# A change to a kernel

A Trainium2 kernel in raw Bass. Each change is traced through the code before it is run; then its result is given, and at the end why.

## The inputs

From the reference program:

~~~python
D_MODEL = 1024
BATCH = 1
SEQ = 1024
DEPTH = 1
RET_HEADS = 4
RET_HEAD_DIM = D_MODEL // 2 // RET_HEADS
RET_WIDTH = RET_HEADS * RET_HEAD_DIM
RET_CHUNK = 128
DN_HEADS = 4
DN_HEAD_DIM = D_MODEL // 2 // DN_HEADS
DN_WIDTH = DN_HEADS * DN_HEAD_DIM
DN_CHUNK = 64
CONV_WIDTH = 4
ROPE_THETA = 10000.0
N_GROUPS = 4
EXPERTS_PER_GROUP = 8
N_EXPERTS = N_GROUPS * EXPERTS_PER_GROUP
TOP_K = 2
D_EXPERT = D_MODEL // 2
N_MOD = 6
NORM_EPS = 1e-6
IN_COLS = 4 * RET_WIDTH + 4 * DN_WIDTH + 2 * DN_HEADS
GRID_W = 64
NA_HEAD_DIM = 64
NA_WIDTH = D_MODEL // 2
NA_HEADS = NA_WIDTH // NA_HEAD_DIM
NA_KH = 8
NA_KW = 16
GLA_HEADS = 4
GLA_VAL_WIDTH = D_MODEL - NA_WIDTH
GLA_DV = GLA_VAL_WIDTH // GLA_HEADS
GLA_DK = GLA_DV // 2
GLA_KEY_WIDTH = GLA_HEADS * GLA_DK
GLA_GATE_RANK = 16
GLA_GATE_NORM = 16.0
GLA_CHUNK = 64
D_MIX = NA_WIDTH + GLA_VAL_WIDTH
D_FF = 4 * D_MODEL
D_IN = sum(IN_SPLITS)
EPS = 1e-6
_drawn_inputs = setup_inputs
def setup_inputs(seed=0):
    out = dict(first_inputs(seed))
    for name, value in second_inputs(seed + 1).items():
        if name != "x":
            out[name + "_2"] = value
    return out
def setup_inputs(seed=0):
    import zlib
    import numpy as np
    out = dict(_drawn_inputs(seed))
    spreads = {}
    factors = {'dn_norm_w': 3.976,
     'norm2_w': 2.831,
     'b_group': 3.707,
     'b_expert': 5.624,
     'final_norm_w': 4.217,
     'ln_mix_g_2': 3.141,
     'na_rpb_2': 143.125,
     'gla_gate_bias_fwd_2': 4.309,
     'gla_gate_bias_bwd_2': 4.503,
     'gla_norm_g_2': 20.675,
     'ln_ff_g_2': 10.845,
     'ln_final_g_2': 21.625}
    for name, (base, spread) in spreads.items():
        noise = np.random.default_rng([zlib.crc32(name.encode()), seed]).standard_normal(out[name].shape)
        drawn = base * np.exp(spread * noise) if base else spread * noise
        out[name] = __import__('jax').numpy.asarray(drawn.astype(out[name].dtype))
    for name, factor in factors.items():
        out[name] = (out[name] * factor).astype(out[name].dtype)
    return out
~~~

## The kernel

This version passes the check below. Parts that the changes do not touch are left out, as marked.

~~~python
import itertools
import math
from collections import namedtuple
from contextlib import ExitStack
import numpy as np
import concourse.bass as bass
from concourse import mybir
F32 = mybir.dt.float32
I32 = mybir.dt.int32
U32 = mybir.dt.uint32
ALU = mybir.AluOpType
ACT = mybir.ActivationFunctionType
# ... lines 13 to 15 left out
T = 1024
# ... lines 17 to 26 left out
GROUPS, PER_GROUP = 4, 8
NE = GROUPS * PER_GROUP
DE = D // 2
FULLS = 2 * T // (P // 2 + 1)
BLOCKS = FULLS + NE // 2
# ... lines 32 to 43 left out
EARLY_AT, TABLES_AT, A_AT, N_AT, U_AT = 3584, 11136, 11904, 11904 + 32 * KB, 11904 + 64 * KB
def shape_constants():
# ... lines 46 to 51 left out
    c["ones"] = np.ones((P, P))
# ... lines 53 to 61 left out
    c["window"] = np.where((k >= start) & (k < start + KW), 0.0, NEG)
# ... lines 63 to 65 left out
    c["ret_mask"] = np.concatenate([np.where(i[None, :] >= j, g ** -(j + 1.0), 0.0) * DH ** -0.5 for g in gamma], 1)
# ... lines 67 to 78 left out
        m.inc = (sem, step)
# ... lines 80 to 83 left out
    def up(self):
        self.made += 1
        return Mark(self.sem, self.made * self.step, self.step)
    def now(self):
        return Mark(self.sem, self.made * self.step, self.step)
    def __call__(self, n):
        return Mark(self.sem, (self.base + n) * self.step, self.step)
class Program:
# ... lines 92 to 94 left out
        self.V, self.A, self.G = self.flag("vector_order"), self.flag("scalar_order"), self.flag("gpsimd_order")
        self.barrier = Signal(nc.alloc_semaphore("barrier"), "barrier")
    def flag(self, name, step=1, new=False):
        if name not in self.signals:
            was = None if new else next((x for x in self.spare[step] if x.name == name), None) or (self.spare[step][0] if self.spare[step] else None)
            if was is None:
                self.count += 1
                self.signals[name] = Signal(self.nc.alloc_semaphore(f"{name}_{self.count}"), name, step, alone=new)
# ... lines 103 to 106 left out
    def on(self, names, loads="", gathers="", way=""):
        names, loads, gathers = names.split(), loads.split(), gathers.split()
        made = [self.flag(n + way) for n in names] + [self.flag(n + way, 16) for n in loads] + [self.flag(n + way, 16, new=True) for n in gathers]
        return namedtuple("Signals", names + loads + gathers)(*made)
    def retire(self, signals):
        for signal in signals:
            self.signals.pop(signal.name)
            if not signal.alone:
                self.spare[signal.step].append(signal)
# ... lines 116 to 164 left out
def transposes(k, bank, src, n=4):
# ... lines 166 to 173 left out
Front = namedtuple("Front", "x xn scrap ss acc ring cT pos posf ang cnt red cos sin w qkvg mod gate1")
RING = 3
# ... lines 176 to 184 left out
def front(k, b, hT, affine, affine_rows, cols, gate2, ret_s, wz):
    s = k.on("acc_zero c_silu ada_step columns_made columns_out affine_ready squared eps_added rstd xn_ready turned_0 turned_1 half_0_out half_1_out projected "
# ... lines 187 to 195 left out
    k.retire(s)
# ... lines 197 to 243 left out
def front_ada_vector(k, s, b, q):
    v, j = k.nc.vector, q // NK
    n, loads = (q, 1) if q < NK else ((q - NK) % RING, (q - NK) // RING + 2)
    v.wait_ge(*(s.wa_0, s.wa_1, s.wa_2, s.wa_3, s.wa_4, s.wa_5, s.wa_6, s.wa_7)[n](loads))
# ... lines 248 to 253 left out
def front_vector(k, s, b, hT, affine, affine_rows, cols, gate2):
    v, V = k.nc.vector, k.V
# ... lines 256 to 260 left out
    v.wait_ge(*s.columns_made(1))
    v.tensor_copy(b.mod[:, 0:2 * NK], k.bank[0][:, 0:2 * NK]).then_inc(*s.columns_out.up().inc)
    v.wait_ge(*s.columns_out(1))
# ... lines 264 to 306 left out
def front_turned_scalar(k, s, hT, affine, i):
    a = k.nc.scalar
    a.wait_ge(*s.turned_0(i + 1))
    for f in range(4):
        src = k.bank[4 + 2 * (i % 2)][:, f * P:(f + 1) * P]
        a.activation(hT[:, f, i * P:(i + 1) * P], src, ACT.Identity, scale=affine[:, 0, f:f + 1], bias=affine[:, 1, f:f + 1]).then_inc(*s.half_0_out.up().inc)
def front_squares_scalar(k, s, b, i):
# ... lines 314 to 317 left out
    a.activation(b.scrap[:, :], b.x[:, i, :], ACT.Square, scale=D ** -0.5, accum_out=b.ss[:, i:i + 1]).then_inc(*s.squared.up().inc)
def front_rows_scalar(k, s, b, i):
# ... lines 320 to 323 left out
    a.activation(b.xn[i % 2][:, :], b.x[:, i, :], ACT.Copy, scale=b.ss[:, i:i + 1]).then_inc(*s.xn_ready.up().inc)
# ... lines 325 to 352 left out
def front_turn(k, s, b, i):
# ... lines 354 to 358 left out
    transposes(k, k.bank[4 + 2 * (i % 2)], b.xn[i % 2][:, 0:BANK]).then_inc(*s.turned_0.up().inc)
    transposes(k, k.bank[5 + 2 * (i % 2)], b.xn[i % 2][:, BANK:]).then_inc(*s.turned_1.up().inc)
def front_columns(k, b, bank, parts):
    for n, j in enumerate(parts):
        for f in range(NK):
            at = j * D + f * P
            t = k.nc.tensor.matmul(bank[:, n * NK + f:n * NK + f + 1], b.acc[:, at:at + P], k.c("ones")[:, 0:1], start=True, stop=True)
    return t
def front_tensor(k, s, b, hT):
# ... lines 368 to 371 left out
    front_columns(k, b, k.bank[0], (0, 1)).then_inc(*s.columns_made.up().inc)
    pe.wait_ge(*s.columns_out(1))
# ... lines 374 to 389 left out
def front_rest(k, s, b, n):
    pe = k.nc.tensor
    if n == 0:
        pe.wait_ge(*s.ada_step(3 * NK))
        front_columns(k, b, k.bank[4], (3, 4))
        for j in range(2 * NK):
            at = (3 + j // NK) * D + j % NK
            t = pe.matmul(k.bank[4][:, 2 * NK + j:2 * NK + j + 1], b.acc[:, at:at + D - j % NK:NK], k.c("ones")[:, 0:1], start=True, stop=True)
# ... lines 398 to 400 left out
    for at, bank in (((2 * D, 5), (2 * D + BANK, 6), (5 * D, 7)), ((5 * D + BANK, 4),))[n]:
        pe.matmul(k.bank[bank][:, :], k.c("ones"), b.acc[:, at:at + BANK], start=True, stop=True).then_inc(*s.rest_made.up().inc)
def rotary_vector(k, s, b):
    v, V = k.nc.vector, k.V
# ... lines 405 to 435 left out
def retention_signals(k):
    return k.on(RET, "wz_loaded", way="_ret")
# ... lines 438 to 440 left out
def retention(k, s, f, hT, retT, z, wz, zero, rpb_rows, conv_s, conv_b):
# ... lines 442 to 451 left out
    k.retire(s)
# ... lines 453 to 497 left out
    v, V = k.nc.vector, k.V
    gamma = [1.0 - 2.0 ** (-5.0 - h) for h in range(RH)]
    bank = k.bank[3 * n:3 * n + 3]
# ... lines 501 to 566 left out
def retention_scalar(k, s, b, f, retT, n):
    a = k.nc.scalar
    bank = k.bank[3 * n:3 * n + 3]
    for i in range(n, NT, 2):
# ... lines 571 to 578 left out
        a.activation(b.kw[n][:, :], b.o[n][:, :], ACT.Square, scale=DH ** -0.5).then_inc(*s.o_squared.up().inc)
# ... lines 580 to 587 left out
    bank = k.bank[3 * n:3 * n + 3]
# ... lines 589 to 651 left out
def delta_conv_signals(k):
    return k.on(CONV_SIGNALS, "w_0 w_1 w_ab_loaded taps_loaded a_log_loaded dt_loaded dn_norm_loaded bias_got bias_stored rpb_spread y_cleared", way="_conv")
# ... lines 654 to 666 left out
def delta_conv(k, s, b, hT, dtok, z, d, rpb_rows, bias_rows, zero, y_rows, ahead):
# ... lines 668 to 686 left out
    k.retire(s)
# ... lines 688 to 707 left out
def delta_conv_tensor(k, s, b, hT, d, ahead):
    pe = k.nc.tensor
    for n in range(12):
        channels_tensor(k, s, b.wbuf, hT, n, [s.raw_ready(2 * (n - 1))] if n >= 2 else [s.ab_taken(2)] if n else [],
                        {0: lambda: delta_gates_turn(k, s, b), LAST_CHANNELS: lambda: delta_conv_turn(k, s, b, LAST_CHANNELS - 1, ahead)}.get(n))
        if n == 1:
            pe.wait_ge(*s.g_ready(1))
            glf = d.gl[:, :, :].rearrange("p m h -> p (m h)")
            for j, table in enumerate(("until", "ones")):
# ... lines 717 to 747 left out
def delta_conv_scalar(k, s, b, dtok, d):
# ... lines 749 to 761 left out
    a.activation(u, u, ACT.Exp, scale=-1.0).then_inc(*A.up().inc)
# ... lines 763 to 791 left out
    v, V = k.nc.vector, k.V
# ... lines 793 to 881 left out
def delta_begin(k, hT, dtok, z, d, deltaT):
# ... lines 883 to 886 left out
    one, s = k.on("zeroed state_ready"), k.on(DELTA_SIGNALS, way="_0")
# ... lines 888 to 890 left out
def delta(k, dtok, z, d, deltaT, res_s, res_b, ahead):
    one, tiles, state = ahead.one, ahead.tiles, ahead.state
    s = [ahead.s] + [k.on(DELTA_SIGNALS, way=f"_{n}") for n in range(1, STREAMS)]
# ... lines 894 to 900 left out
    k.retire(one + sum(s, ()))
# ... lines 902 to 909 left out
    v, V = k.nc.vector, k.V
    bank = delta_banks(k, n)
# ... lines 912 to 975 left out
def delta_scalar(k, s, b, deltaT, n):
    a = k.nc.scalar
    bank = delta_banks(k, n)
    Y, vn, o, sq = b.eg, b.qT, b.B, b.at
    yield from pause(n * DELTA_LAG - AHEAD if n else 0)
    for c in range(NT // STREAMS):
# ... lines 982 to 1007 left out
        a.activation(sq, bank[0][:, :], ACT.Square, scale=DH ** -0.5).then_inc(*s.o_squared.up().inc)
# ... lines 1009 to 1048 left out
def delta_tensor(k, one, s, b, dtok, state, n):
    pe = k.nc.tensor
    bank = delta_banks(k, n)
    BM, U, X, Y, R, vn, o = (b.dec, b.kb), b.gb, b.qT, b.eg, b.kT, b.qT, b.B
    yield from pause(n * DELTA_LAG - AHEAD if n else 0)
    for c in range(NT // STREAMS):
# ... lines 1055 to 1060 left out
        pe.matmul(bank[0][:, :], k.c("ones"), b.gb, start=True, stop=True).then_inc(*s.g_summed.up().inc)
# ... lines 1062 to 1128 left out
Residual = namedtuple("Residual", "w x xn tmp ss gate1")
# ... lines 1130 to 1134 left out
def residual_signals(k):
    return k.on("out_made rows_gated x_added squared eps_added rstd xn_ready turned_0 turned_1 half_0_out half_1_out",
                "w_got_0 w_got_1 x_got_0 x_got_1 x_got_2 x_got_3 x_stored xn_stored_0 xn_stored_1", way="_res")
# ... lines 1138 to 1143 left out
def residual(k, s, b, retT, deltaT, hT, affine, x_out, xn_out, route_s, route_w):
    residual_sync(k, s, b, x_out, xn_out, route_s, route_w)
# ... lines 1146 to 1150 left out
    k.retire(s)
def residual_sync(k, s, b, x_out, xn_out, route_s, route_w):
# ... lines 1153 to 1156 left out
    route_load(k, route_s, route_w)
    for m in range(NT):
# ... lines 1159 to 1161 left out
        sy.dma_start(xn_out[m * P:(m + 1) * P, :], b.xn[m % 2][:, :]).then_inc(*(s.xn_stored_0, s.xn_stored_1)[m % 2].up().inc)
# ... lines 1163 to 1180 left out
def residual_turn(k, s, b, m):
# ... lines 1182 to 1185 left out
    transposes(k, k.bank[at], b.xn[m % 2][:, 0:BANK]).then_inc(*s.turned_0.up().inc)
    if m >= 2:
        pe.wait_ge(*s.half_1_out(4 * (m - 1)))
    transposes(k, k.bank[at + 1], b.xn[m % 2][:, BANK:]).then_inc(*s.turned_1.up().inc)
# ... lines 1190 to 1216 left out
def residual_scalar(k, s, b, hT, affine):
    a = k.nc.scalar
    for m in range(NT + 1):
        if m < NT:
            x, xn, ss = b.x[m][:, :], b.xn[m % 2][:, :], b.ss[:, m:m + 1]
# ... lines 1222 to 1225 left out
            a.activation(xn, x, ACT.Square, scale=D ** -0.5, accum_out=ss).then_inc(*s.squared.up().inc)
            a.wait_ge(*s.squared(m + 1))
            a.wait_ge(*s.rstd(m + 1))
            a.activation(xn, x, ACT.Copy, scale=ss).then_inc(*s.xn_ready.up().inc)
        if m:
            a.wait_ge(*s.turned_0(m))
            for f in range(4):
                src = k.bank[4 + 2 * ((m - 1) % 2)][:, f * P:(f + 1) * P]
                a.activation(hT[:, f, (m - 1) * P:m * P], src, ACT.Identity, scale=affine[:, 2, f:f + 1], bias=affine[:, 3, f:f + 1]).then_inc(*s.half_0_out.up().inc)
Route = namedtuple("Route", "wr br lg eq gp top ix ixf sel hot both a1 a2 a3 earlier cnt low left upto0 upto1 first lines whole blk ef place w2 row_of blk_of parts hp0 hp1 hb0 hb1 pos lT fresh")
# ... lines 1236 to 1242 stand in the diff
    sy.dma_start(b.w[:, :, 0:GROUPS], io["w_group"].rearrange("(k p) c -> p k c", p=P)).then_inc(*s.w_group_loaded.up().inc)
    sy.dma_start(b.w[:, :, GROUPS:], io["w_expert"].rearrange("(k p) c -> p k c", p=P)).then_inc(*s.w_expert_loaded.up().inc)
    sy.dma_start(b.b[:, 0:GROUPS], spread(io["b_group"], GROUPS)).then_inc(*s.b_group_loaded.up().inc)
    sy.dma_start(b.b[:, GROUPS:], spread(io["b_expert"], NE)).then_inc(*s.b_expert_loaded.up().inc)
def route(k, loads, weights, h2T, gates, where, tokens, experts):
    early, late = packed(k, "route", N_AT), packed(k, "route", N_AT + 144 * KB)
    b = Route(weights.w, weights.b, early("logits", NT, NL), early("eq", NT, NE), early("gp", NT, 8), early("top", NT, 8), early("ix", NT, 8, dt=U32),
              early("ixf", NT, 8), early("sel", NT, PER_GROUP), late("hot", 2, NT, NE), early("both", NT, NE), late("a1", NT), late("a2", NT), late("a3", NT),
              early("earlier", NT + 1, NE), early("cnt", NE, NT), early("low", NE), early("left", NE), early("upto0", 2, NE + 16), early("upto1", 2, NE + 16),
# ... lines 1252 to 1264 stand in the diff
        at += -at % 32
        made = k.at(f"{stage}_{name}", at, P, *shape, dt=dt)
        at += 4 * math.prod(shape)
        return made
    return area
def route_tensor(k, s, loads, b, h2T):
    pe = k.nc.tensor
    pe.wait_ge(*loads.w_group_loaded(1))
    pe.wait_ge(*loads.w_expert_loaded(1))
    thin_projection(k, b.wr, h2T, NL, 4).then_inc(*s.columns_made.up().inc)
    for m in range(NT):
        side = thin_side(m // 4, NL)
        pe.wait_ge(*s.columns_out(m // 4 + 1))
        t = pe.transpose(k.bank[6 * (m // 4)][:, m * NL:(m + 1) * NL], b.lT[side, m * P:(m + 1) * P], k.c("ident")[side, side])
    t.then_inc(*s.logits_made.up().inc)
    pe.wait_ge(*s.chosen_ready(1))
    flat = lambda ap: ap.rearrange("p m e -> p (m e)")
# ... lines 1282 to 1289 stand in the diff
            t = pe.matmul(k.bank[3][:, 0:BLOCKS], (b.hp0, b.hp1)[j][:, :], (b.hb0, b.hb1)[j][:, :], start=n + j == 0, stop=n + j == NT)
            t.then_inc(*s.places_read.up().inc)
def route_scalar(k, s, b):
    a = k.nc.scalar
    for h in range(2):
        side = thin_side(h, NL)
        a.wait_ge(*s.columns_made(1))
        a.activation(b.lT[side, h * BANK:(h + 1) * BANK], k.bank[4 + h][side, :], ACT.Copy).then_inc(*s.columns_out.up().inc)
    a.wait_ge(*s.group_shifted(1))
# ... lines 1299 to 1305 stand in the diff
    v.wait_ge(*V.now())
    picked = b.both[:, :, :].rearrange("p m (g e) -> p m g e", g=GROUPS)
    v.tensor_tensor(picked, lg[:, :, GROUPS:].rearrange("p m (g e) -> p m g e", g=GROUPS), wide(b.eq[:, :, 0:GROUPS], 3, PER_GROUP), ALU.mult).then_inc(*V.up().inc)
    v.wait_ge(*V.now())
    v.tensor_reduce(b.sel[:, :, :], picked.rearrange("p m g e -> p m e g"), AX.X, ALU.add).then_inc(*V.up().inc)
# ... lines 1311 to 1322 left out
    v.tensor_tensor(a2, top[:, :, 1:2].squeeze(2), top[:, :, 0:1].squeeze(2), ALU.subtract).then_inc(*s.ratio_ready.up().inc)
    v.wait_ge(*s.ratio_exp(1))
    v.scalar_tensor_tensor(a3, a2, 1.0, a1, ALU.add, ALU.mult).then_inc(*V.up().inc)
    v.wait_ge(*V.now())
    v.reciprocal(gates[:, :, 0:1].squeeze(2), a3).then_inc(*V.up().inc)
    v.wait_ge(*V.now())
    v.tensor_tensor(gates[:, :, 1:2].squeeze(2), gates[:, :, 0:1].squeeze(2), a2, ALU.mult).then_inc(*V.up().inc)
    for j in range(2):
        v.tensor_tensor(b.hot[:, j], wide(k.c("row")[:, 0:NE], 1, NT), ixf[:, :, j:j + 1].broadcast_to([P, NT, NE]), ALU.is_equal).then_inc(*V.up().inc)
    v.wait_ge(*V.now())
    v.tensor_tensor(b.both[:, :, :], b.hot[:, 0], b.hot[:, 1], ALU.add).then_inc(*V.up().inc)
    v.memset(b.earlier[:, 0, :], 0.0).then_inc(*V.up().inc)
    for n in range(NT):
# ... lines 1336 to 1342 stand in the diff
            at = 2 * n + j
            if at >= 2:
                v.wait_ge(*s.places_read(at - 1))
            v.tensor_scalar((b.hp0, b.hp1)[j][:, :], k.c("row"), b.row_of[:, n, j:j + 1], None, ALU.is_equal).then_inc(*V.up().inc)
            v.tensor_scalar((b.hb0, b.hb1)[j][:, :], k.c("row")[:, 0:BLOCKS], b.blk_of[:, n, j:j + 1], k.c("token")[:, n:n + 1],
                            ALU.is_equal, ALU.mult).then_inc(*s.places_ready.up().inc)
# ... lines 1349 to 1355 stand in the diff
    v.wait_ge(*s.logits_made(1))
    v.wait_ge(*loads.b_group_loaded(1))
    v.wait_ge(*loads.b_expert_loaded(1))
    for h in range(2):
        src = k.bank[6 * h][:, 4 * h * NL:4 * (h + 1) * NL].rearrange("p (m e) -> p m e", e=NL)
# ... lines 1361 to 1368 left out
    for n in range(NT):
        v.max_index(ix[:, n, :], top[:, n, :], gp[:, n, :]).then_inc(*V.up().inc)
    v.wait_ge(*V.now())
    v.tensor_copy(ixf[:, :, 0:1], ix[:, :, 0:1]).then_inc(*V.up().inc)
    v.tensor_tensor(gp[:, :, 0:GROUPS], gp[:, :, 0:GROUPS], top[:, :, 0:1].broadcast_to([P, NT, GROUPS]), ALU.subtract).then_inc(*s.group_shifted.up().inc)
# ... lines 1374 to 1380 stand in the diff
    v.tensor_scalar(b.low[:, :], rows, -float(P // 2), None, ALU.add).then_inc(*V.up().inc)
    v.memset(b.upto0[:, :, 0:16], 0.0).then_inc(*V.up().inc)
    v.memset(b.upto1[:, :, 0:16], 0.0).then_inc(*V.up().inc)
    v.wait_ge(*V.now())
    v.tensor_tensor(b.cnt[:, :, :], b.low[:, :].unsqueeze(2).broadcast_to([P, NE, NT]), wide(k.c("steps"), 1, NE), ALU.is_gt).then_inc(*V.up().inc)
# ... lines 1386 to 1394 left out
    v.tensor_copy(b.first[:, :, :], b.upto0[:, :, 16:]).then_inc(*V.up().inc)
    for n, d in enumerate((1, 2, 4, 8, 16)):
        src, dst = ((b.upto0, b.upto1), (b.upto1, b.upto0))[n % 2]
        v.wait_ge(*V.now())
        v.tensor_tensor(dst[:, :, 16:], src[:, :, 16:], src[:, :, 16 - d:16 - d + NE], ALU.add).then_inc(*V.up().inc)
# ... lines 1400 to 1405 stand in the diff
    v.wait_ge(*V.now())
# ... lines 1407 to 1415 stand in the diff
    v.tensor_tensor(b.fresh[:, :], b.ef[:, 1:SAME], b.ef[:, 0:SAME - 1], ALU.is_gt).then_inc(*V.up().inc)
    v.wait_ge(*V.now())
    v.scalar_tensor_tensor(b.fresh[:, :], b.ef[:, 1:SAME], float(NE), b.fresh[:, :], ALU.is_lt, ALU.mult).then_inc(*V.up().inc)
# ... lines 1419 to 1425 stand in the diff
    return known
def route_places_vector(k, s, b, where):
    v, V = k.nc.vector, k.V
    ranks = k.bank[1][:, 0:NT * NE].rearrange("p (m e) -> p m e", m=NT)
    in_full, in_half, place = b.lines[:, 0, :], b.lines[:, 1, :], b.place[:, :, :]
    v.tensor_scalar(in_half, b.first[:, 1, :], float(P // 2), float(FULLS * P), ALU.mult, ALU.add).then_inc(*V.up().inc)
# ... lines 1432 to 1448 left out
    v.tensor_copy(where[:, :, :], b.pos[:, :, :]).then_inc(*V.up().inc)
    v.wait_ge(*V.now())
    v.tensor_scalar(b.parts[:, 0], where[:, :, :], P - 1, None, ALU.bitwise_and).then_inc(*V.up().inc)
    v.tensor_scalar(b.parts[:, 1], where[:, :, :], 7, None, ALU.logical_shift_right).then_inc(*V.up().inc)
# ... lines 1453 to 1457 left out
ROWS_AHEAD = 6
SETS = 3
KNOWN = FULLS + NE + 3
SAME = 15
def experts_units():
    order = [(0, False), (1, False)]
    for g in range(NE // 2):
        order += [(FULLS + g, True), (g + 2, False)]
    order += [(g, False) for g in range(NE // 2 + 2, FULLS)]
# ... lines 1467 to 1471 left out
UNITS = experts_units()
UNIT_OF_LOAD = [u for u, (_, loads, _) in enumerate(UNITS) for _ in loads]
def experts_pass(k, scale, shift, tokens, experts, known, xn, ys, indices, begin_next):
    n_at = lambda kb: N_AT + kb * KB
    sets = [[k.at(f"e_w{j}_{n}", n_at(48 * n + 16 * j), P, NK, DE) for j in range(2)] + [k.at(f"e_w2_{n}", n_at(48 * n + 32), P, DE // P, D)] for n in range(SETS)]
    b = Experts(*([w[j] for w in sets] for j in range(3)), [k.at(f"e_rows{n}", A_AT + 4 * n * KB, P, D) for n in range(ROWS_AHEAD)],
                k.at("e_idx", n_at(158), P, BLOCKS + 1, 8, dt=U32),
                [k.at(f"e_xsT{n}", n_at(144 + 4 * n), P, NK, P) for n in range(2)], k.at("e_act", n_at(152), P, DE), k.at("e_hid", n_at(154), P, DE),
                k.at("e_hidT", n_at(156), P, DE), [k.at(f"e_y{n}", A_AT + (24 + 4 * n) * KB, P, D) for n in range(2)])
    s = k.on("idx_ready up_made half_0_turned hid_turned half_1_turned down_made silu_ready hidT_out half_0_out y_out_a hid_ready half_1_out y_out_v",
# ... lines 1482 to 1491 stand in the diff
    begin_next()
    k.meet()
    for signal, step in ((s.half_0_turned, 1), (s.half_1_turned, 1), (s.half_0_out, 4), (s.half_1_out, 4)):
        signal.made = signal.base + step * (BLOCKS + 1)
    return s
def used_blocks(engine, experts):
    at = FULLS + NE
    return [engine.value_load(experts[0:1, at + n:at + n + 1], min_val=0, max_val=(NE, NE, 2 * NE)[n]) for n in range(3)]
def group_used(used, at):
    column, _, pair = UNITS[min(at, BLOCKS - 1)]
    return used[2] > (2 * (column - FULLS) if pair else max(2 * (column - 2), 0))
def unit_used(used, unit):
    column, _, pair = unit
    return used[1] > 2 * (column - FULLS) if pair else used[0] > column
def experts_loaded(s):
    return (s.up_loaded_0, s.up_loaded_1, s.up_loaded_2), (s.gate_loaded_0, s.gate_loaded_1, s.gate_loaded_2), (s.down_loaded_0, s.down_loaded_1, s.down_loaded_2)
def experts_sync(k, s, b, experts, known):
    sy = k.nc.sync
    sy.wait_ge(*known)
    used = used_blocks(sy, experts)
    experts_load_group(k, s, b, experts, used, 0)
# ... lines 1513 to 1515 left out
def experts_load_group(k, s, b, experts, used, at):
# ... lines 1517 to 1519 left out
    with sy.If(group_used(used, at)):
        for u in range(at, min(at + 2, BLOCKS)):
            experts_load(k, s, b, experts, used, u)
        experts_load_group(k, s, b, experts, used, at + 2)
    with sy.Else():
        first = UNITS[at][1][0]
        for got in experts_loaded(s):
            for n in range(SETS):
                before, after = (len([x for x in loads if x % SETS == n]) for loads in (range(first), range(first, len(UNIT_OF_LOAD))))
# ... lines 1529 to 1531 left out
def experts_load(k, s, b, experts, used, u):
    sy, io = k.nc.sync, k.io
    up, gate, down = experts_loaded(s)
    column, loads, pair = UNITS[u]
    there = unit_used(used, UNITS[u])
    if not pair and 1 < column < SAME:
        there = sy.value_load(experts[0:1, KNOWN + column - 1:KNOWN + column], min_val=0, max_val=1) > 0
    tables = [2 * column - FULLS + h if pair else column for h in range(len(loads))]
    which = [sy.value_load(experts[0:1, table:table + 1], min_val=0, max_val=NE - 1) for table in tables]
    for load, e in zip(loads, which):
# ... lines 1542 to 1549 left out
    for load, e in zip(loads, which):
        n = load % SETS
        if load >= SETS:
            sy.wait_ge(*s.down_made(UNIT_OF_LOAD[load - SETS] + 1))
            sy.wait_ge(*down[n](load // SETS))
        rows = io["w2"][ds(e, 1)].squeeze(0).rearrange("(k p) f -> p k f", p=P)
# ... lines 1556 to 1570 stand in the diff
    if at >= ROWS_AHEAD:
        g.wait_ge(*s.half_1_turned(at - ROWS_AHEAD + 1))
        g.wait_ge(*got(at // ROWS_AHEAD))
    g.indirect_dma_start(out=b.rows[n][:, :], out_offset=None, in_=xn[:, :],
                         in_offset=bass.IndirectOffsetOnAxis(ap=b.idx[:, column, 0:1], axis=0)).then_inc(*got.up().inc)
def experts_gather_group(k, s, b, xn, used, at):
    g = k.nc.gpsimd
    experts_gather(k, s, b, xn, at)
    if at == BLOCKS - 1:
        experts_gather(k, s, b, xn, BLOCKS)
        experts_gathers_done(k, s, BLOCKS + 1)
        return
    with g.If(group_used(used, at)):
        experts_gather(k, s, b, xn, at + 1)
        experts_gather_group(k, s, b, xn, used, at + 2)
    with g.Else():
        experts_gathers_done(k, s, at + 1)
def experts_gathers_done(k, s, issued):
    for n, got in enumerate(experts_rows_got(s)):
        k.nc.gpsimd.wait_ge(*got(len(range(n, issued, ROWS_AHEAD))))
def experts_turn(k, s, b, at, half):
    out = (s.half_0_turned, s.half_1_turned)[half]
    for q in range(4):
        f = half * 4 + q
        t = k.nc.tensor.transpose(k.bank[half][:, q * P:(q + 1) * P], b.rows[at % ROWS_AHEAD][:, f:f + D - NK + 1:NK], k.c("ident"))
# ... lines 1596 to 1599 left out
def experts_blocks(engine, used, work, skip, rest, at=0):
# ... lines 1601 to 1603 left out
    with engine.If(group_used(used, at)):
        for u in range(at, end):
            with engine.If(unit_used(used, UNITS[u])):
# ... lines 1607 to 1609 left out
        experts_blocks(engine, used, work, skip, rest, end)
    with engine.Else():
        rest(at, BLOCKS - at)
def experts_matmul(pe, out, xT, weights, start, stop):
    if len(weights) == 1:
        return pe.matmul(out, xT, weights[0], start=start, stop=stop)
    for h, w in enumerate(weights):
# ... lines 1617 to 1625 stand in the diff
        experts_turn(k, s, b, 0, half)
    def work(at):
        n, loads = at % 2, UNITS[at][1]
        sets = [load % SETS for load in loads]
        for load in loads:
# ... lines 1631 to 1633 left out
        for part in range(2):
            cols = slice(part * HALF, (part + 1) * HALF)
            for j, w in enumerate((b.w1, b.w3)):
                if part == 0 and j:
                    for load in loads:
# ... lines 1639 to 1646 left out
        for part in range(2):
# ... lines 1648 to 1651 left out
            if part == 0:
                pe.wait_ge(*got[(at + 1) % ROWS_AHEAD]((at + 1) // ROWS_AHEAD + 1))
                experts_turn(k, s, b, at + 1, 0)
                experts_turn(k, s, b, at + 1, 1)
        for load in loads:
# ... lines 1657 to 1667 left out
    def skip(at):
        pe.wait_ge(*s.half_0_out(4 * (at + 1)))
        pe.wait_ge(*s.half_1_out(4 * (at + 1)))
        pe.wait_ge(*got[(at + 1) % ROWS_AHEAD]((at + 1) // ROWS_AHEAD + 1))
# ... lines 1672 to 1684 left out
    experts_blocks(pe, used, work, skip, rest)
def experts_rows_out(k, s, b, n, half, scale, shift):
    for q in range(4):
        f = half * 4 + q
        dst, src = b.xsT[n][:, f, :], k.bank[half][:, q * P:(q + 1) * P]
        if half:
# ... lines 1691 to 1699 stand in the diff
    def work(at):
        n = at % 2
        if at >= 2:
            a.wait_ge(*stored[n](at // 2))
        for part in range(2):
            a.wait_ge(*s.up_made(4 * at + 2 * part + 1))
            if at:
                a.wait_ge(*s.hid_ready(2 * (at - 1) + part + 1))
            a.activation(b.act[:, part * HALF:(part + 1) * HALF], experts_up_bank(k, part, 0), ACT.Silu).then_inc(*s.silu_ready.up().inc)
        for part in range(2):
            a.wait_ge(*s.hid_turned(2 * at + part + 1))
            a.activation(b.hidT[:, part * HALF:(part + 1) * HALF], k.bank[2 + part][:, 0:HALF], ACT.Copy).then_inc(*s.hidT_out.up().inc)
        a.wait_ge(*s.half_0_turned(at + 2))
        experts_rows_out(k, s, b, 1 - n, 0, scale, shift)
        a.wait_ge(*s.down_made(at + 1))
        a.activation(b.y[n][:, 0:BANK], k.bank[5][:, :], ACT.Copy).then_inc(*s.y_out_a.up().inc)
        a.wait_ge(*s.y_out_a(at + 1))
        a.wait_ge(*s.y_out_v(at + 1))
        a.dma_start(ys[UNITS[at][0] * P:(UNITS[at][0] + 1) * P, :], b.y[n][:, :]).then_inc(*stored[n].up().inc)
    def skip(at):
        a.wait_ge(*s.up_made(4 * at))
        a.wait_ge(*s.half_0_turned(at + 2))
        experts_rows_out(k, s, b, 1 - at % 2, 0, scale, shift)
        a.drain()
        a.sem_inc(s.silu_ready.sem, 2)
        a.sem_inc(s.hidT_out.sem, 2)
        a.sem_inc(s.y_out_a.sem, 1)
        a.sem_inc(stored[at % 2].sem, 16)
    def rest(at, blocks):
        a.drain()
        a.sem_inc(s.silu_ready.sem, 2 * blocks)
        a.sem_inc(s.hidT_out.sem, 2 * blocks)
        a.sem_inc(s.half_0_out.sem, 4 * blocks)
        a.sem_inc(s.y_out_a.sem, blocks)
        for n in range(min(blocks, 2)):
            a.sem_inc(stored[(at + n) % 2].sem, 16 * ((blocks + 1 - n) // 2))
# ... lines 1736 to 1744 stand in the diff
    def work(at):
        n = at % 2
        for part in range(2):
            cols = slice(part * HALF, (part + 1) * HALF)
            v.wait_ge(*s.silu_ready(2 * at + part + 1))
            v.wait_ge(*s.up_made(4 * at + 2 * part + 2))
            if at:
                v.wait_ge(*s.hid_turned(2 * at))
            v.tensor_tensor(b.hid[:, cols], b.act[:, cols], experts_up_bank(k, part, 1), ALU.mult).then_inc(*s.hid_ready.up().inc)
        v.wait_ge(*s.half_1_turned(at + 2))
        experts_rows_out(k, s, b, 1 - n, 1, scale, shift)
        v.wait_ge(*s.down_made(at + 1))
        if at >= 2:
            v.wait_ge(*stored[n](at // 2))
        v.tensor_copy(b.y[n][:, BANK:], k.bank[6][:, :]).then_inc(*s.y_out_v.up().inc)
    def skip(at):
        v.wait_ge(*s.up_made(4 * at))
        v.wait_ge(*s.half_1_turned(at + 2))
        experts_rows_out(k, s, b, 1 - at % 2, 1, scale, shift)
        v.drain()
        v.sem_inc(s.hid_ready.sem, 2)
        v.sem_inc(s.y_out_v.sem, 1)
    def rest(at, blocks):
        v.drain()
        v.sem_inc(s.hid_ready.sem, 2 * blocks)
        v.sem_inc(s.half_1_out.sem, 4 * blocks)
        v.sem_inc(s.y_out_v.sem, blocks)
    experts_blocks(v, used, work, skip, rest)
Mix = namedtuple("Mix", "x y idx xn ss norm_w gate2 nT w qkvr cols gates where")
# ... lines 1774 to 1776 left out
def mix_areas(k, cols, gates, where, gate2):
    u = lambda kb: U_AT + int(kb * KB)
    return Mix([k.at(f"x_tile{n}", u(80 + 4 * n), P, D) for n in range(4)], [[k.at(f"y{n}_{j}", u(48 + 8 * n + 4 * j), P, D) for j in range(2)] for n in range(2)],
# ... lines 1780 to 1783 left out
               k.at("qkvr", u(0), P, NT, 3 * BANK), cols, gates, where)
def mix_signals(k):
    return k.on("x_summed squared_1 rstd_1 x_normed squared_2 rstd_2 xn_ready turned_0 turned_1 half_0_out half_1_out projected r_out qk_out v_out idx_ready eps_added",
                "x_got_0 x_got_1 x_got_2 x_got_3 x_stored_0 x_stored_1 x_stored_2 x_stored_3 w_got_0 w_got_1 w_got_2 norm_got", "y0_got_0 y1_got_0 y0_got_1 y1_got_1", way="_mix")
# ... lines 1788 to 1814 left out
def mix_indices(k, s, b):
    g = k.nc.gpsimd
    for i in range(NT):
        for j in range(2):
            g.tensor_copy(b.idx[2 * i + j][:, :], b.where[:, i, j:j + 1]).then_inc(*s.idx_ready.up().inc)
# ... lines 1820 to 1856 left out
def mix_vector_rows(k, s, b, i):
    v, V, n = k.nc.vector, k.V, i % 2
    y0, y1, x, gt = b.y[n][0][:, :], b.y[n][1][:, :], b.x[i % 4][:, :], b.gates[:, i, :]
# ... lines 1860 to 1896 left out
def mix_scalar_rows(k, s, b, x_dram, x_out, i):
    a, x, xn = k.nc.scalar, b.x[i % 4][:, :], b.xn[i % 2][:, :]
# ... lines 1899 to 1905 left out
    a.activation(xn, x, ACT.Square, scale=D ** -0.5, accum_out=b.ss[:, 4 * i:4 * i + 1]).then_inc(*s.squared_1.up().inc)
# ... lines 1907 to 1909 left out
    a.activation(xn, x, ACT.Square, scale=D ** -0.5, accum_out=b.ss[:, 4 * i + 1:4 * i + 2]).then_inc(*s.squared_2.up().inc)
    a.wait_ge(*s.squared_2(i + 1))
    a.wait_ge(*s.rstd_2(i + 1))
    a.activation(xn, x, ACT.Copy, scale=b.ss[:, 4 * i + 1:4 * i + 2]).then_inc(*s.xn_ready.up().inc)
def mix_scalar_turned(k, s, b, i):
    a = k.nc.scalar
    a.wait_ge(*s.turned_0(i + 1))
    for f in range(4):
        a.activation(b.nT[:, f, i * P:(i + 1) * P], k.bank[6][:, f * P:(f + 1) * P], ACT.Identity, scale=b.cols[:, 2, f:f + 1]).then_inc(*s.half_0_out.up().inc)
# ... lines 1919 to 1926 left out
def mix_turn(k, s, b, i):
# ... lines 1928 to 1932 left out
    transposes(k, k.bank[6], b.xn[i % 2][:, 0:BANK]).then_inc(*s.turned_0.up().inc)
    transposes(k, k.bank[7], b.xn[i % 2][:, BANK:]).then_inc(*s.turned_1.up().inc)
# ... lines 1935 to 1951 left out
def decay_signals(k):
    return k.on("up_zero z_made z_out la_made la_biased la_part la_soft la_ready", "gates_got", way="_decay")
def decay_prefetch(k, s, b):
# ... lines 1955 to 1958 left out
    for n, way in enumerate(("fwd", "bwd")):
        for h in range(2):
            sy.dma_start(b.gu[thin_side(h, 2 * RANK), n * KW2:(n + 1) * KW2][n * RANK:(n + 1) * RANK, :], io[f"gate_up_{way}"]).then_inc(*s.gates_got.up().inc)
        sy.dma_start(b.gbias[:, n * KW2:(n + 1) * KW2], spread(io[f"gate_bias_{way}"], KW2)).then_inc(*s.gates_got.up().inc)
    sy.dma_start(b.ng[:, :], io["gla_norm_g"].unsqueeze(1)).then_inc(*s.gates_got.up().inc)
def decay(k, s, b, mix_s, nT):
# ... lines 1965 to 1981 left out
        bank = k.bank[(m + 2) % 6]
# ... lines 1983 to 1989 left out
    for n in range(2):
# ... lines 1991 to 1994 left out
        a.activation(t, t, ACT.Exp, scale=-1.0).then_inc(*s.la_part.up().inc)
# ... lines 1996 to 2010 left out
def gla(k, mix_s, mix_b, decay_s, decay_b, bias_rows, near):
    s = [k.on(GLA, way="_fwd"), k.on(GLA, way="_bwd")]
    d = k.on("unit_made unit_out", "wv_got wqk_0 wqk_1 val_odd_got bias_got", way="_near")
# ... lines 2014 to 2035 left out
    k.retire(s[0] + s[1])
# ... lines 2037 to 2063 left out
        bank = k.bank[6 + u % 2]
# ... lines 2065 to 2101 left out
    v, V = k.nc.vector, k.V
    bank = k.bank[3 * n:3 * n + 3]
# ... lines 2104 to 2166 left out
def gla_scalar(k, s, b, qkvr, ng, n):
    a = k.nc.scalar
    bank = k.bank[3 * n:3 * n + 3]
    for _ in range(2 * n):
        yield
    for r in range(NT):
# ... lines 2173 to 2177 left out
        a.activation(b.eb[:, :], bank[0][:, 0:KW2], ACT.Exp, scale=1.0 / 16.0).then_inc(*s.eb_ready.up().inc)
        a.activation(b.enb[:, :], bank[0][:, 0:KW2], ACT.Exp, scale=-1.0 / 16.0).then_inc(*s.enb_ready.up().inc)
        if r:
            a.wait_ge(*s.state_ready(2 * RH * r))
        a.activation(b.dec[:, :, :], bank[1][:, 0:4].rearrange("p (a b) -> p a b", b=2), ACT.Exp, scale=1.0 / 16.0).then_inc(*s.dec_ready.up().inc)
        yield
        a.wait_ge(*s.ek_diff(c))
        a.activation(b.ek[:, :], b.ek[:, :], ACT.Exp, scale=1.0 / 16.0).then_inc(*s.ek_ready.up().inc)
# ... lines 2186 to 2192 left out
        a.activation(qkvr[:, i, 0:BANK], bank[0][:, :], ACT.Copy, scale=ng[:, 0:1]).then_inc(*s.mix_out.up().inc)
# ... lines 2194 to 2215 left out
    bank = k.bank[3 * n:3 * n + 3]
# ... lines 2217 to 2282 left out
def neighbourhood(k, d, b):
    k.nc.vector.wait_ge(*d.bias_got(1))
    s = k.on("q_ready scored neg_max exp_ready sum_inverse weights_ready rows_turned pT_out av_made mix_out")
# ... lines 2286 to 2290 left out
    k.retire(s + d)
# ... lines 2292 to 2296 left out
def near_scalar(k, s, b, n):
    a, q2, sc, st = k.nc.scalar, b.q2[n], b.sc[n], b.st[n]
    yield from pause(n)
    for u, i, p in near_rows(n):
# ... lines 2301 to 2303 left out
        a.activation(q2[0:W, 0:W], b.qkT[0:W, p, at], ACT.Copy, scale=NAD ** -0.5).then_inc(*k.A.up().inc)
        a.activation(q2[W:P, W:P], b.qkT[W:P, p, at], ACT.Copy, scale=NAD ** -0.5).then_inc(*s.q_ready.up().inc)
# ... lines 2306 to 2313 left out
    v, V, sc, st = k.nc.vector, k.V, b.sc[n], b.st[n]
# ... lines 2315 to 2344 left out
    pe, bank = k.nc.tensor, k.bank[n]
# ... lines 2346 to 2366 left out
Out = namedtuple("Out", "x xn ss hT n_qkT qkvr cols sums")
# ... lines 2368 to 2373 left out
def out_signals(k):
    return k.on("mixed_summed squared eps_added rstd xn_ready turned_0 turned_1 half_0_out half_1_out",
                "x_got_0 x_got_1 x_got_2 x_got_3 x_got_4 x_got_5 x_got_6 x_got_7", way="_out")
# ... lines 2377 to 2394 left out
def out_turn(k, s, b, mlp_s, m):
# ... lines 2396 to 2404 left out
    transposes(k, k.bank[at], b.xn[m % 2][:, 0:BANK]).then_inc(*s.turned_0.up().inc)
    transposes(k, k.bank[at + 1], b.xn[m % 2][:, BANK:]).then_inc(*s.turned_1.up().inc)
# ... lines 2407 to 2423 left out
def out_turned_scalar(k, s, b, m):
    a = k.nc.scalar
    a.wait_ge(*s.turned_0(m + 1))
    for f in range(4):
        src = k.bank[out_turn_banks(m)][:, f * P:(f + 1) * P]
        a.activation(b.hT[:, f, m * P:(m + 1) * P], src, ACT.Identity, scale=b.cols[:, 3, f:f + 1]).then_inc(*s.half_0_out.up().inc)
# ... lines 2430 to 2445 left out
def out_row_scalar(k, s, b, mlp_s, m):
    a, x, xn, ss = k.nc.scalar, b.x[m][:, :], b.xn[m % 2][:, :], b.ss[:, m:m + 1]
# ... lines 2448 to 2450 left out
    a.activation(xn, x, ACT.Square, scale=D ** -0.5, accum_out=ss).then_inc(*s.squared.up().inc)
    a.wait_ge(*s.squared(m + 1))
    a.wait_ge(*s.rstd(m + 1))
    a.activation(xn, x, ACT.Copy, scale=ss).then_inc(*s.xn_ready.up().inc)
# ... lines 2455 to 2481 left out
def mlp_signals(k):
    return k.on("product_made copied relu_ready added u_ready w_summed h_summed u_summed x_added squared eps_added rstd row_ready",
                "w_got_0 w_got_1 w_got_2 w_got_3 norm_got half_stored rest_stored", way="_mlp")
# ... lines 2485 to 2538 left out
def mlp_operands(b, hT, ph):
# ... lines 2540 to 2543 left out
    tokens = (quadrant(xT, 0, 0), quadrant(xT, 1, 0), sums[1], sums[0], quadrant(xT, 0, 1), s4, quadrant(xT, 1, 1))
    return tokens, (b11, b21, e2, e1, b12, b22, b21)
TURN_AFTER = {(0, 6, 0): (0, 1), (0, 6, 1): (2,), (0, 6, 2): (3,), (1, 0, 1): (4,), (1, 0, 2): (5,), (1, 0, 3): (6,), (1, 1, 0): (7,)}
def mlp_tensor(k, s, b, out_s, out_b):
    pe = k.nc.tensor
    for ph in range(PHASES):
        tokens, weights = mlp_operands(b, out_b.hT, ph)
        for step in range(STEPS):
            mlp_step_waits(k, s, out_s, ph, step)
            x, w = tokens[step], weights[step]
# ... lines 2554 to 2591 left out
def mlp_scalar(k, s, b, x, out):
# ... lines 2593 to 2603 left out
    for at in range(NT):
# ... lines 2605 to 2607 left out
        a.activation(b.sq[:, :], x[at][:, :], ACT.Square, scale=D ** -0.5, accum_out=b.ss[:, at:at + 1]).then_inc(*s.squared.up().inc)
# ... lines 2609 to 2714 left out
def load_constants(k, kept, early, cols):
    s = k.on("", "constants_loaded")
# ... lines 2717 to 2721 left out
    k.retire(s)
def build(nc, io, out):
    with ExitStack() as ctx:
        k = Program(nc, ctx, io)
        sb = lambda name, *shape, dt=F32: ctx.enter_context(k.area(name, shape, dt))
        k.bank = [ctx.enter_context(nc.psum_tensor(f"bank{n}", [P, BANK], F32)) for n in range(8)]
# ... lines 2728 to 2739 left out
        affine, gates = k.at("affine", TABLES_AT, P, 4, NK), k.at("gates", TABLES_AT + 128, P, NT, 2)
        where, tokens = k.at("where", TABLES_AT + 192, P, NT, 2, dt=U32), k.at("tokens", TABLES_AT + 256, P, BLOCKS + 1, dt=U32)
        experts = k.at("experts", TABLES_AT + 448, P, KNOWN + SAME - 1, dt=I32)
# ... lines 2743 to 2751 left out
        retention(k, ret_s, b, hT, retT, z, wz, zero, rpb_rows, conv_s, conv_b)
        ahead = delta_begin(k, hT, dtok, z, d, deltaT)
        delta_conv(k, conv_s, conv_b, hT, dtok, z, d, rpb_rows, bias_rows, zero, y_rows, ahead)
        res_s = residual_signals(k)
        delta(k, dtok, z, d, deltaT, res_s, res_b, ahead)
# ... lines 2757 to 2767 stand in the diff
        near_s = gla(k, mix_s, mix_b, decay_s, decay_b, bias_rows, near)
        k.retire(mix_s + decay_s + experts_s)
        out_s, out_b = out_signals(k), out_areas(k, near, mix_b.qkvr, cols)
        mlp_s, mlp_b = mlp_signals(k), mlp_areas(k)
        out_prefetch(k, mlp_s, mlp_b)
# ... lines 2773 to 2807 left out
~~~

## The check

Each version is built for the chip and then run in the instruction-level simulator with its race detector on. The run must end, and the outputs must be finite and agree with the reference within bounds. A version can fail by a data race, a semaphore race, a deadlock, NaN or inf, wrong values, a read of memory that it has not written, or a refusal by the build. The simulator fills memory that was never written with NaN and refuses most reads of bytes that still belong to an earlier tile.

## Change 1, to the kernel above

~~~diff
--- before.py
+++ after.py
@@ -1236,7 +1236,7 @@
 NL = GROUPS + NE
 RouteWeights = namedtuple("RouteWeights", "w b")
 def route_loads(k):
-    return k.on("", "w_group_loaded w_expert_loaded b_group_loaded b_expert_loaded", way="_route"), \
+    return k.on("counts_ready counts_laid", "w_group_loaded w_expert_loaded b_group_loaded b_expert_loaded", way="_route"), \
         RouteWeights(k.at("route_w", front_at(82), P, NK, NL), k.at("route_b", front_at(84), P, NL))
 def route_load(k, s, b):
     sy, io = k.nc.sync, k.io
@@ -1252,13 +1252,15 @@
               late("first", 2, NE), late("lines", 2, NE), late("whole", NE), early("blk", FULLS + NE, NE), early("ef", FULLS + NE), late("place", NT, NE),
               late("w2", NT, NE), late("row_of", NT, 2), late("blk_of", NT, 2), late("parts", 2, NT, 2, dt=U32), late("hp0", P), late("hp1", P), late("hb0", BLOCKS),
               late("hb1", BLOCKS), late("pos", NT, 2), early("lT", T), early("fresh", SAME - 1))
-    s = k.on("columns_made columns_out logits_made group_shifted group_exp ratio_ready ratio_exp chosen_ready ranks_made counts_ready counts_laid places_ready places_read")
+    s = k.on("columns_made columns_out logits_made group_shifted group_exp ratio_ready ratio_exp chosen_ready ranks_made places_ready places_read")
     route_tensor(k, s, loads, b, h2T)
     route_scalar(k, s, b)
-    known = route_vector(k, s, loads, b, gates, where, tokens, experts)
+    total = route_vector(k, s, loads, b, gates, where, tokens)
     k.meet(sync=False)
     k.retire(s)
-    return known
+    k.nc.tensor.wait_ge(*loads.counts_ready(1))
+    k.nc.tensor.matmul(k.bank[5][:, 0:FULLS + NE], k.c("ones"), b.ef[:, :], start=True, stop=True).then_inc(*loads.counts_laid.up().inc)
+    return route_tables_vector(k, loads, b, total, experts)
 def packed(k, stage, at):
     def area(name, *shape, dt=F32):
         nonlocal at
@@ -1282,8 +1284,6 @@
     pe.matmul(k.bank[1][:, 0:NT * NE], k.c("before"), flat(b.both[:, :, :]), start=True, stop=False)
     pe.matmul(k.bank[1][:, 0:NT * NE], k.c("ones"), flat(b.earlier[:, 0:NT, :]), start=False, stop=True)
     pe.matmul(k.bank[2][:, 0:NE], k.c("ones"), b.earlier[:, NT, :], start=True, stop=True).then_inc(*s.ranks_made.up().inc)
-    pe.wait_ge(*s.counts_ready(1))
-    pe.matmul(k.bank[5][:, 0:FULLS + NE], k.c("ones"), b.ef[:, :], start=True, stop=True).then_inc(*s.counts_laid.up().inc)
     for n in range(NT):
         for j in range(2):
             pe.wait_ge(*s.places_ready(2 * n + j + 1))
@@ -1299,7 +1299,7 @@
     a.activation(b.gp[:, :, 0:GROUPS], b.gp[:, :, 0:GROUPS], ACT.Exp).then_inc(*s.group_exp.up().inc)
     a.wait_ge(*s.ratio_ready(1))
     a.activation(b.a2[:, :], b.a2[:, :], ACT.Exp).then_inc(*s.ratio_exp.up().inc)
-def route_vector(k, s, loads, b, gates, where, tokens, experts):
+def route_vector(k, s, loads, b, gates, where, tokens):
     v, V = k.nc.vector, k.V
     lg, gp, top, ix, ixf, a1, a2, a3 = b.lg, b.gp, b.top, b.ix, b.ixf, b.a1[:, :], b.a2[:, :], b.a3[:, :]
     route_groups_vector(k, s, loads, b)
@@ -1336,7 +1336,7 @@
         v.wait_ge(*V.now())
         m = s.chosen_ready.up() if n == NT - 1 else V.up()
         v.tensor_tensor(b.earlier[:, n + 1, :], b.earlier[:, n, :], b.both[:, n, :], ALU.add).then_inc(*m.inc)
-    known = route_blocks_vector(k, s, b, experts)
+    total = route_blocks_vector(k, s, b)
     route_places_vector(k, s, b, where)
     for n in range(NT):
         for j in range(2):
@@ -1349,7 +1349,7 @@
     v.wait_ge(*s.places_read(2 * NT))
     v.tensor_copy(tokens[:, 0:BLOCKS], k.bank[3][:, 0:BLOCKS]).then_inc(*V.up().inc)
     v.memset(tokens[:, BLOCKS:], 0).then_inc(*V.up().inc)
-    return known
+    return total
 def route_groups_vector(k, s, loads, b):
     v, V = k.nc.vector, k.V
     lg, gp, top, ix, ixf = b.lg, b.gp, b.top, b.ix, b.ixf
@@ -1374,7 +1374,7 @@
     v.wait_ge(*s.group_exp(1))
     v.tensor_reduce(b.a1[:, :], gp[:, :, 0:GROUPS], AX.X, ALU.add).then_inc(*V.up().inc)
     v.tensor_tensor(b.eq[:, :, 0:GROUPS], wide(k.c("row")[:, 0:GROUPS], 1, NT), ixf[:, :, 0:1].broadcast_to([P, NT, GROUPS]), ALU.is_equal).then_inc(*V.up().inc)
-def route_blocks_vector(k, s, b, experts):
+def route_blocks_vector(k, s, b):
     v, V = k.nc.vector, k.V
     rows, row = k.bank[2][:, 0:NE], k.c("row")
     v.wait_ge(*s.ranks_made(1))
@@ -1400,6 +1400,10 @@
     total = dst[:, :, 16:]
     v.wait_ge(*V.now())
     v.tensor_tensor(b.first[:, :, :], total, b.first[:, :, :], ALU.subtract).then_inc(*V.up().inc)
+    v.wait_ge(*V.now())
+    return total
+def route_tables_vector(k, s, b, total, experts):
+    v, V = k.nc.vector, k.V
     v.tensor_scalar(b.blk[:, 0:2, :], total, k.c("token")[:, 0:1], None, ALU.is_le).then_inc(*V.up().inc)
     v.wait_ge(*V.now())
     v.tensor_reduce(b.left[:, 0:2], b.blk[:, 0:2, :], AX.X, ALU.add).then_inc(*V.up().inc)
@@ -1407,9 +1411,9 @@
     v.tensor_scalar(b.ef[:, 0:FULLS], k.c("ident")[:, 0:FULLS], b.left[:, 0:1], None, ALU.mult).then_inc(*V.up().inc)
     v.tensor_scalar(b.ef[:, FULLS:], k.c("ident")[:, 0:NE], b.left[:, 1:2], None, ALU.mult).then_inc(*s.counts_ready.up().inc)
     v.tensor_copy(experts[:, FULLS + NE:FULLS + NE + 2], total[:, :, NE - 1:NE].squeeze(2)).then_inc(*V.up().inc)
-    v.tensor_scalar(b.a3[:, 0:1], total[:, 0, NE - 1:NE], 2.0, -4.0, ALU.mult, ALU.add).then_inc(*V.up().inc)
-    v.wait_ge(*V.now())
-    v.tensor_tensor(b.a3[:, 0:1], b.a3[:, 0:1], total[:, 1, NE - 1:NE], ALU.max).then_inc(*V.up().inc)
+    v.tensor_scalar(b.low[:, 0:1], total[:, 0, NE - 1:NE], 2.0, -4.0, ALU.mult, ALU.add).then_inc(*V.up().inc)
+    v.wait_ge(*V.now())
+    v.tensor_tensor(b.low[:, 0:1], b.low[:, 0:1], total[:, 1, NE - 1:NE], ALU.max).then_inc(*V.up().inc)
     v.wait_ge(*s.counts_laid(1))
     v.tensor_copy(b.ef[:, :], k.bank[5][:, 0:FULLS + NE]).then_inc(*V.up().inc)
     v.wait_ge(*V.now())
@@ -1419,7 +1423,7 @@
     v.wait_ge(*V.now())
     v.tensor_copy(experts[:, KNOWN:], b.fresh[:, :]).then_inc(*V.up().inc)
     v.tensor_scalar(b.ef[:, :], b.ef[:, :], float(NE - 1), None, ALU.min).then_inc(*V.up().inc)
-    v.tensor_copy(experts[:, KNOWN - 1:KNOWN], b.a3[:, 0:1]).then_inc(*V.up().inc)
+    v.tensor_copy(experts[:, KNOWN - 1:KNOWN], b.low[:, 0:1]).then_inc(*V.up().inc)
     v.wait_ge(*V.now())
     known = V.up()
     v.tensor_copy(experts[:, 0:FULLS + NE], b.ef[:, :]).then_inc(*known.inc)
@@ -1482,10 +1486,10 @@
              "up_loaded_0 up_loaded_1 up_loaded_2 gate_loaded_0 gate_loaded_1 gate_loaded_2 down_loaded_0 down_loaded_1 down_loaded_2 y_stored_0 y_stored_1",
              "rows_got_0 rows_got_1 rows_got_2 rows_got_3 rows_got_4 rows_got_5")
     experts_sync(k, s, b, experts, known)
-    experts_gpsimd(k, s, b, tokens, experts, xn, indices)
-    experts_tensor(k, s, b, experts)
-    experts_scalar(k, s, b, experts, scale, shift, ys)
-    experts_vector(k, s, b, experts, scale, shift)
+    experts_gpsimd(k, s, b, tokens, experts, known, xn, indices)
+    experts_tensor(k, s, b, experts, known)
+    experts_scalar(k, s, b, experts, known, scale, shift, ys)
+    experts_vector(k, s, b, experts, known, scale, shift)
     k.nc.sync.wait_ge(*s.down_made(BLOCKS))
     k.nc.sync.wait_ge(*s.y_out_a(BLOCKS))
     k.nc.sync.wait_ge(*s.y_out_v(BLOCKS))
@@ -1556,15 +1560,15 @@
         sy.dma_start(b.w2[n][:, :, :], rows, cond=there, bounds_check="skip_entire_dma").then_inc(*down[n].up().inc)
 def experts_rows_got(s):
     return (s.rows_got_0, s.rows_got_1, s.rows_got_2, s.rows_got_3, s.rows_got_4, s.rows_got_5)
-def experts_gpsimd(k, s, b, tokens, experts, xn, indices):
+def experts_gpsimd(k, s, b, tokens, experts, known, xn, indices):
     g = k.nc.gpsimd
-    used = used_blocks(g, experts)
     g.tensor_copy(b.idx[:, :, 0:1].squeeze(2), tokens[:, :]).then_inc(*s.idx_ready.up().inc)
     g.wait_ge(*s.idx_ready(1))
     for at in range(ROWS_AHEAD):
         experts_gather(k, s, b, xn, at)
     indices()
-    experts_gather_group(k, s, b, xn, used, ROWS_AHEAD)
+    g.wait_ge(*known)
+    experts_gather_group(k, s, b, xn, used_blocks(g, experts), ROWS_AHEAD)
 def experts_gather(k, s, b, xn, at):
     g, n = k.nc.gpsimd, at % ROWS_AHEAD
     got, column = experts_rows_got(s)[n], UNITS[at][0] if at < BLOCKS else BLOCKS
@@ -1617,9 +1621,10 @@
         tokens = slice(h * P // 2, (h + 1) * P // 2)
         t = pe.matmul(out[tokens, :], xT[:, tokens], w, start=start, stop=stop)
     return t
-def experts_tensor(k, s, b, experts):
+def experts_tensor(k, s, b, experts, known):
     pe = k.nc.tensor
     (up, gate, down), got = experts_loaded(s), experts_rows_got(s)
+    pe.wait_ge(*known)
     used = used_blocks(pe, experts)
     pe.wait_ge(*got[0](1))
     for half in range(2):
@@ -1691,9 +1696,10 @@
             k.nc.vector.tensor_scalar(dst, src, scale[:, f:f + 1], shift[:, f:f + 1], ALU.mult, ALU.add).then_inc(*s.half_1_out.up().inc)
         else:
             k.nc.scalar.activation(dst, src, ACT.Identity, scale=scale[:, f:f + 1], bias=shift[:, f:f + 1]).then_inc(*s.half_0_out.up().inc)
-def experts_scalar(k, s, b, experts, scale, shift, ys):
+def experts_scalar(k, s, b, experts, known, scale, shift, ys):
     a = k.nc.scalar
     stored = (s.y_stored_0, s.y_stored_1)
+    a.wait_ge(*known)
     used = used_blocks(a, experts)
     a.wait_ge(*s.half_0_turned(1))
     experts_rows_out(k, s, b, 0, 0, scale, shift)
@@ -1736,9 +1742,10 @@
     experts_blocks(a, used, work, skip, rest)
     for n in range(2):
         a.wait_ge(*stored[n].now())
-def experts_vector(k, s, b, experts, scale, shift):
+def experts_vector(k, s, b, experts, known, scale, shift):
     v = k.nc.vector
     stored = (s.y_stored_0, s.y_stored_1)
+    v.wait_ge(*known)
     used = used_blocks(v, experts)
     v.wait_ge(*s.half_1_turned(1))
     experts_rows_out(k, s, b, 0, 1, scale, shift)
@@ -2757,11 +2764,11 @@
         route_s, route_w = route_loads(k)
         residual(k, res_s, res_b, retT, deltaT, hT, affine, x_rows[0], xn_rows, route_s, route_w)
         known = route(k, route_s, route_w, hT, gates, where, tokens, experts)
-        k.retire(route_s)
         mix_s, mix_b, decay_s, decay_b = mix_signals(k), mix_areas(k, cols, gates, where, gate2), decay_signals(k), decay_areas(k)
         experts_s = experts_pass(k, affine_rows[:, 0, :], affine_rows[:, 1, :], tokens, experts, known, xn_rows, y_rows,
                                  lambda: mix_indices(k, mix_s, mix_b), lambda: mix_prefetch(k, mix_s, mix_b, x_rows[0]))
         decay_prefetch(k, decay_s, decay_b)
+        k.retire(route_s)
         near = near_areas(k)
         mix(k, mix_s, mix_b, x_rows[0], x_rows[1], y_rows)
         decay(k, decay_s, decay_b, mix_s, mix_b.nT)
~~~

### Trace

1. Hunks in order.
 - `route_loads`: two step-1 signals, `counts_ready` and `counts_laid`, join the four load signals.
 - `route`: those two leave `s`; after `k.meet(sync=False)` and `k.retire(s)`, PE waits and multiplies `ones` by `b.ef` into bank 5, then `route_tables_vector` is emitted.
 - `route_tensor`: the same wait and matmul are removed.
 - `route_vector`: returns `total`, not `known`; `experts` is dropped.
 - `route_blocks_vector`: split after `b.first`, with an added `V.now()` wait.
 - Tables: `b.a3[:, 0:1]` becomes `b.low[:, 0:1]` in four places.
 - `experts_pass` and its four engine functions: `known` is passed; PE, scalar and vector wait on it before `used_blocks`; gpsimd waits after six gathers and `indices()`.
 - `build`: `k.retire(route_s)` moves below `decay_prefetch`.

2. Names. `k.on("counts_ready counts_laid", "w_group_loaded ...", way="_route")` builds a namedtuple with fields without the suffix, so `loads.counts_ready` and `loads.counts_laid` exist. `__call__` gives `(base + n) * step`, so `loads.counts_ready(1)` may be emitted for PE before the vector side calls `up()`. The target is base+1, and the only increment is on `b.ef[:, FULLS:]`. For `counts_laid` the only increment is the matmul. Inside the tables function `s` is the `loads` tuple, so `s.counts_ready` and `s.counts_laid` resolve; no other field is used there.

3. Can the handshake form a cycle? Vector order after the meet: `blk`, wait, `left`, wait, `ef` halves (`counts_ready`), copies and `low`, then `v.wait_ge(*s.counts_laid(1))`. PE order: wait `counts_ready(1)`, matmul, and only later `pe.wait_ge(*known)`. Vector needs PE's matmul; PE needs only `ef` before it. Sync waits `known` and takes no part in this meet. Gpsimd gathers 0 to 5 without `known`: `if at >= ROWS_AHEAD` is false there, so neither `half_1_turned` nor an earlier gather is awaited. No cycle.

4. Removed waits on PE. Formerly the bank 5 matmul stood before the place matmuls. Those wait on `places_ready`, which vector now issues without the counts in between, so nothing in that chain needs `counts_laid`. Bank 5 was last read by scalar for `b.lT` (`k.bank[4 + h]`, h=1), ordered by `columns_out` and by the meet. Bank 5's next reader is the vector copy after `counts_laid(1)`; PE's expert matmuls wait `known`, whose increment follows that copy. No bank conflict from the move: vector touches bank 5 only after the matmul's own increment, as the Trainium skill asks of a producing engine instruction (PSUM page).

5. Is the table complete when `known` arrives? FULLS = 2048 // 65 = 31, BLOCKS = 47, KNOWN = 31 + 32 + 3 = 66. `used_blocks` reads columns 63, 64, 65. Columns 63:65 come from `total`; 65 is `experts[:, KNOWN - 1:KNOWN]` from `low`; 66:80 come from `fresh`. All are issued before `v.wait_ge(*V.now())`, which precedes the final copy of 0:63 that carries `known`. So each engine reading after `known` sees all columns. `V` is incremented by vector alone, so later increments cannot meet the wait early.

6. Gpsimd runs ahead of `known`: what does it touch? It reads `tokens` and `where`, both written by vector before the meet. It writes `b.idx` at N_AT+158 KB, 48*8*4 = 1536 bytes, and the row tiles A_AT to A_AT+24 KB, below N_AT = A_AT+32 KB. The live table buffers `upto1`, `blk`, `left`, `ef`, `low`, `fresh` are all `early`. Early bytes: 1152+1024+5*256+1024+1152+1024+128+128+384+384+8064+256+4096+56 = 20152, so N_AT to about N_AT+20 KB. `late` begins at N_AT+144 KB and sums to about 7 KB, under 158 KB. No overlap with gather or index writes. The mix index bytes come from left-out lines 1780 to 1783; they must outlive the expert weights and buffers (N_AT to about N_AT+160 KB), so they are not in the early region. Whether they could lie on a constant is not shown.

7. Does `total` survive until after the places? The loop's fifth trip, n=4, has dst = `upto1`, an early buffer. In the passing version sync waits only `known`, which preceded `route_places_vector`, and then loads weight set 0 (N_AT, 48 KB) over the early buffers. An access by the place stage to them would have raced with that load, so the left-out place lines do not rewrite `upto1`. Sync now starts its loads after the later `known`, when every table read is done.

8. `low` in place of `a3`. `low` is [P, NE] F32, early, last seen read by the `cnt` comparison, followed by several `V.now()` waits. The first write `low = 2*full - 4` and the `max` are separated by `v.wait_ge(*V.now())`. The `max` is awaited before the copy: `counts_laid` alone would not do it, but the `V.now()` after the bank 5 copy covers it. The copy to I32 is followed by another `V.now()` before `known`, so the sync load over `low` is ordered after its last read. Operands are legal: vector with SBUF tensors, one tensor input per `tensor_scalar`.

9. The split point. `b.first` is subtracted, then `V.now()` is awaited, then places read `b.first[:, 1, :]`. Formerly a later `V.now()` did that job; the added wait replaces it. After the meet, `blk` reads `total`, already awaited.

10. PE reading `ef`: the first half carries a `V` increment and the second `counts_ready`, both on vector. The ScalarE/VectorE queues are strict FIFO by the Trainium skill (PSUM page), and `counts_ready` is on the later of the two, so this handoff is the same in kind at its new place. Its matmul spans 63 columns, within one bank.

11. Expert-buffer writes. Scalar and vector write `xsT` at N_AT+144 KB, over `late`, after `known`; late readers ended by the meet. Expert PE waits `known` before the first `experts_turn` into banks 0 and 1, whose vector readers ended before the meet.

12. Later retirement. `route_s` stays out of the spare pool while mix, decay and experts allocate: four step-16 and two step-1 signals. That can cost at most six semaphores more. The earlier retired sets (conv with eleven loads, residual nine, the front's `wa_0` to `wa_7`) leave spares for only some of the 24 load signals that mix, decay and experts take. Nothing of `counts_*` is pending when retired, since vector awaited `counts_laid` and PE awaited `counts_ready`.

13. Weighing. No certain fault stands. The riskiest new access is gpsimd writing indices and rows while tables are still being built; the address sums in step 6 separate them, and `g.wait_ge(*known)` precedes `used_blocks`. The residue is the unseen place of the mix indices. The forecast is a pass.

Verdict before the run: it passes the check (chance of passing: 87 in 100).

### Result

The version passed the check. It also gave the right result on a Trainium2 chip.

## Why change 1 passed

A near version failed with a data race:

~~~text
RaceCondition: Single-core race (core 0)
READ(route_first_1_5547) without proper synchronization with prior op WRITE(route_first_1_5547) which is DVE instruction #691, but this READ is only synchronized with DVE instructions through #690.
Prior Instruction I-5756 : DVE TensorTensor wait:S[vector_order_1]>=191 out=[dt.float32@route_first_1_5547_set:[[64, 128], [1, 64]]] in=[dt.float32@route_upto1_1_5546_set+16:[[96, 128], [48, 2], [1, 32]], dt.float32@route_first_1_5547_set:[[64, 128], [1, 64]]] op=AluOpType.subtract  update:S[vector_order_1]++1
[cut]
~~~

From that version to this one:

~~~diff
--- before.py
+++ after.py
@@ -1401,4 +1401,5 @@
     v.wait_ge(*V.now())
     v.tensor_tensor(b.first[:, :, :], total, b.first[:, :, :], ALU.subtract).then_inc(*V.up().inc)
+    v.wait_ge(*V.now())
     return total
 def route_tables_vector(k, s, b, total, experts):
~~~

The riskiest place is the cut in `route_blocks_vector`. Its last write is the in-place subtract into `b.first`. In the kernel before the change, the `blk` comparison followed, and a `v.wait_ge(*V.now())` stood behind it, so the `left`, `ef` and `counts_laid` work ran only after `first` was complete, and `route_places_vector` came later still. Change 1 moves all of that behind the meet. The first statement of `route_places_vector` that touches data now follows directly: `v.tensor_scalar(in_half, b.first[:, 1, :], ...)`. The added `v.wait_ge(*V.now())` before `return total` orders that read after the subtract.

The near version differs by that one line. Its message names the write, I-5756, a DVE subtract with output `route_first_1_5547`, instruction #691, and a READ synchronized only through #690. The reading instruction is cut; it is likely that `tensor_scalar`. The message reports the missing synchronization, and the Trainium skill's VectorE page states the rule behind it: queue order and the DRAIN do not make a same-engine read-after-write safe; a semaphore wait does. The near version's chip behaviour is not run.

The moved tables are also ordered: `counts_ready`, the bank 5 matmul, `counts_laid`, then `known`, on which every engine waits before `used_blocks`.

The trace in hindsight. The forecast was right. Step 9 decided it: it names the subtract, the read of `b.first[:, 1, :]`, the wait that formerly covered it and the added one that replaces it. Recounted: 31, 47 and 66, the 20152 early bytes, 1536 index bytes and `upto1` as the last destination all hold. Steps 6, 7 and 12 leaned on left-out lines: the mix index addresses, the middle of the place stage, and the pool of spare semaphores. The pass settles those for the build and the simulator, including the absence of a cycle in step 3. Step 13 ranked the early gpsimd gathers as riskiest; the near run shows the `first` handoff as the place that broke when its line was missing.

To carry over. When a block of vector work is moved out from between a write and a later read on the same engine, check whether the waits inside that block were what ordered the read, and find the wait that replaces them at the cut.
